# A change to a kernel

A Trainium2 kernel in raw Bass. Each change is traced through the code before it is run; then its result is given, and at the end why.

## The inputs

From the reference program:

~~~python
D_MODEL = 1024
BATCH = 1
SEQ = 2048
DEPTH = 1
HEAD_DIM = 64
N_Q_HEADS = 8
N_KV_HEADS = 2
GQA_GROUP = N_Q_HEADS // N_KV_HEADS
ATTN_WIDTH = N_Q_HEADS * HEAD_DIM
KV_WIDTH = N_KV_HEADS * HEAD_DIM
WINDOW = 128
BLOCK = 128
POOL_WIDTH = D_MODEL - ATTN_WIDTH
POOL_SIZES = (2, 4, 8, 16)
N_POOL_GROUPS = len(POOL_SIZES)
POOL_GROUP_DIM = POOL_WIDTH // N_POOL_GROUPS
IN_WIDTH = ATTN_WIDTH + 2 * KV_WIDTH + POOL_WIDTH
MIX_WIDTH = ATTN_WIDTH + POOL_WIDTH
N_BUCKETS = 32
MAX_DISTANCE = 128
D_FF = -(-8 * D_MODEL // (3 * 256)) * 256
PLE_DIM = 256
EPS = 1e-6
kernel_name = "hymba_swa_sink_pool_hybrid"
_drawn_inputs = setup_inputs
def setup_inputs(seed: int = 0) -> dict:
    key = jax.random.key(seed)
    ks = jax.random.split(key, 20)
    f32 = jnp.float32
    nrm = lambda k, shape, s: jax.random.normal(k, shape, f32) * s
    return {
        "x": nrm(ks[0], (BATCH, SEQ, D_MODEL), 1.0),
        "p": nrm(ks[1], (DEPTH, BATCH, SEQ, PLE_DIM), 1.0),
        "w_in": nrm(ks[2], (DEPTH, D_MODEL, IN_WIDTH), D_MODEL ** -0.5),
        "w_out": nrm(ks[3], (DEPTH, MIX_WIDTH, D_MODEL), MIX_WIDTH ** -0.5),
        "g_attn_norm": 1.0 + nrm(ks[4], (DEPTH, D_MODEL), 0.05),
        "g_q": 1.0 + nrm(ks[5], (DEPTH, HEAD_DIM), 0.05),
        "g_k": 1.0 + nrm(ks[6], (DEPTH, HEAD_DIM), 0.05),
        "attn_sinks": nrm(ks[7], (DEPTH, N_Q_HEADS), 1.0),
        "rel_bias": nrm(ks[8], (N_BUCKETS, N_Q_HEADS), 0.3),
        "w_pool": nrm(ks[9], (DEPTH, N_POOL_GROUPS, POOL_GROUP_DIM, POOL_GROUP_DIM), POOL_GROUP_DIM ** -0.5),
        "pool_scale": 1.0 + nrm(ks[10], (DEPTH, POOL_WIDTH), 0.1),
        "g_ffn_norm": 1.0 + nrm(ks[11], (DEPTH, D_MODEL), 0.05),
        "w_gate": nrm(ks[12], (DEPTH, D_MODEL, D_FF), D_MODEL ** -0.5),
        "w_up": nrm(ks[13], (DEPTH, D_MODEL, D_FF), D_MODEL ** -0.5),
        "w_down": nrm(ks[14], (DEPTH, D_FF, D_MODEL), D_FF ** -0.5),
        "g_ple_norm": 1.0 + nrm(ks[15], (DEPTH, D_MODEL), 0.05),
        "w_ple_gate": nrm(ks[16], (DEPTH, D_MODEL, D_MODEL), D_MODEL ** -0.5),
        "w_ple_proj": nrm(ks[17], (DEPTH, PLE_DIM, D_MODEL), PLE_DIM ** -0.5),
    }
def setup_inputs(seed=0):
    import zlib
    import numpy as np
    out = dict(_drawn_inputs(seed))
    spreads = {}
    factors = {'g_q': 8.0, 'g_k': 8.0, 'attn_sinks': 200.0, 'g_ple_norm': 7.747, 'rel_bias': 3.402}
    for name, (base, spread) in spreads.items():
        noise = np.random.default_rng([zlib.crc32(name.encode()), seed]).standard_normal(out[name].shape)
        drawn = base * np.exp(spread * noise) if base else spread * noise
        out[name] = __import__('jax').numpy.asarray(drawn.astype(out[name].dtype))
    for name, factor in factors.items():
        out[name] = (out[name] * factor).astype(out[name].dtype)
    return out
~~~

## The kernel

This version passes the check below. Parts that the changes do not touch are left out, as marked.

~~~python
import numpy as np
from contextlib import ExitStack
import concourse.bass as bass
from concourse import mybir
F32 = mybir.dt.float32
F32R = mybir.dt.float32r
BF16 = mybir.dt.bfloat16
ALU = mybir.AluOpType
ACT = mybir.ActivationFunctionType
AX = mybir.AxisListType
P = 128
HEAD_DIM = 64
NQ = 8
NKV = 2
PAIRS = NQ // NKV
QW = NQ * HEAD_DIM
KVW = NKV * HEAD_DIM
# ... lines 18 to 21 left out
CARRY = 16
N_BUCKETS = 32
MAX_DISTANCE = 128
EPS = 1e-6
MASKED = -1e30
BAND = 3 * P - 1
T = 512
NB = T // P
PANEL = 1024
KB = 1024
WIDE, ROWS, ROWS2, WRAW, WHI, WLO, STAGE, HNT, GAIN1, GAIN2, RING0, JUNK, SMALL = (
    96, 128, 144, 161, 169, 177, 185, 193, 197, 201, 205, 213, 217)
FPAIRS = 11
OPS = 7
# ... lines 36 to 41 stand in the diff
FIRST, FIFTH, SIXTH, THIRD, SEVENTH, SECOND, FOURTH = range(PRODUCTS)
ADDED_TO = ((0, 0), (1, 1), (0, 1), (0, 1), (1, 1), (0, 0), (1, 0))
# ... lines 44 to 79 left out
def build(nc, x, p, w_in, w_out, g_attn, g_q, g_k, sinks, rel_bias, w_pool, pool_scale, g_ffn,
          w_gate, w_up, w_down, g_ple, w_ple_gate, w_ple_proj, identity, onehot, edge, out):
    S, D = x.shape
    KC = D // P
    NT = S // T
# ... lines 85 to 90 stand in the diff
    with ctx:
        sbase = (nc.sbuf_base + 63) // 64 * 64
        def sb(name, shape, kb, dt=F32):
            return nc.alloc_sbuf_tensor_at(name, list(shape), dt, offset=sbase + int(kb * KB))
        def sem(name):
            return ctx.enter_context(nc.semaphore(name))
# ... lines 97 to 99 left out
        rel_rows = sb("rel_rows", [P, NQ, P], 16)
# ... lines 101 to 103 left out
        scores = sb("scores", [P, PAIRS, 2, 2 * P + 1], 48)
        bias = sb("bias", [P, PAIRS, 2, 2 * P], 56.0625)
        u = sb("u", [P, NPOOL, CARRY + T], 64.0625)
        sums = sb("sums", [P, 2 * (CARRY + T)], 72.3125)
        sum_a, sum_b = sums[:, 0:CARRY + T], sums[:, CARRY + T:2 * (CARRY + T)]
        gk = sb("gk", [P, KVW], 76.4375)
        gq = sb("gq", [P, KVW], HNT + 2)
        v_hi = sb("v_hi", [P, 2, KVW], RING0 + 2.5, F32R)
        v_lo = sb("v_lo", [P, 2, KVW], RING0 + 3.5, F32R)
        qT_hi = sb("qT_hi", [P, PAIRS, P], 76.9375, F32R)
        qT_lo = sb("qT_lo", [P, PAIRS, P], 78.9375, F32R)
        kT_lo = sb("kT_lo", [P, (NB + 1) * P], 80.9375, F32R)
# ... lines 116 to 119 left out
        kT_hi = sb("kT_hi", [P, (NB + 1) * P], RING0, F32R)
# ... lines 121 to 124 left out
        qkv0 = sb("qkv0", [P, NB, QKW + KVW], ROWS2)
        qk_sq = sb("qk_sq", [P, QKW], ROWS2 + 12)
# ... lines 127 to 132 stand in the diff
        g1 = sb("g1", [P, D], GAIN1)
        g2 = sb("g2", [P, D], GAIN2)
        squares = sb("squares", [P, D], JUNK, BF16)
        squares2 = sb("squares2", [P, D], GAIN1, BF16)
        onehot_sb = qkv0[0:N_BUCKETS + 1, 0, 0:3 * P]
# ... lines 138 to 146 left out
        ring_hi = [sb(f"ring{i}_hi", [P, 2, T], at, F32R) for i, at in enumerate((RING0, WRAW, WHI))]
        ring_lo = [sb(f"ring{i}_lo", [P, 2, T], at + 4, F32R)
                   for i, at in enumerate((RING0, WRAW, WHI))]
# ... lines 150 to 155 left out
        cg = sb("cg", [P, T], WLO)
        cu = sb("cu", [P, T], WLO + 2)
        th = sb("th", [P, T], WLO + 4)
        glu = sb("glu", [P, T], WLO + 6)
# ... lines 160 to 174 left out
        hn_hi = [sb("hn_hi_first", [P, KC, T], 0, F32R), sb("hn_hi_second", [P, KC, T], WRAW, F32R)]
        hn_lo = [sb("hn_lo_first", [P, KC, T], 16, F32R), sb("hn_lo_second", [P, KC, T], WLO, F32R)]
# ... lines 177 to 182 left out
        def sb_small(name, shape):
            at = small[0]
            small[0] += (int(np.prod(shape[1:])) * 4 + 31) // 32 * 32
            return nc.alloc_sbuf_tensor_at(name, list(shape), F32, offset=sbase + at)
        ident = sb_small("ident", [P, P])
        rel_sb = sb_small("rel_sb", [N_BUCKETS, NQ])
        edge_sb = sb_small("edge_sb", [P, NPOOL, CARRY])
        scale_sb = sb_small("scale_sb", [P, NPOOL])
        sink = sb_small("sink", [P, 2, PAIRS])
        neg_sink = sb_small("neg_sink", [P, 2, PAIRS])
# ... lines 193 to 195 left out
        minus_half = sb_small("minus_half", [P, 1])
# ... lines 197 to 202 left out
        assert sbase + small[0] <= nc.sbuf_usable_end, (sbase + small[0], nc.sbuf_usable_end)
# ... lines 204 to 220 stand in the diff
        n2T, n2_copied = sem("norm2_T"), sem("norm2_copied")
# ... lines 222 to 226 left out
        qkn_done, kcarried, vstaged, tqk, kstaged, qstaged, v_hi_done = (
            sem("qk_normalised"), sem("k_carried"), sem("v_staged"), sem("qk_T"),
            sem("k_staged"), sem("q_staged"), sem("v_hi"))
# ... lines 230 to 239 left out
        outp, out_added, h1_stored, h_landed = (
            sem("out_banks"), sem("out_added"), sem("h1_stored"), sem("h_landed"))
# ... lines 242 to 267 left out
        def ple_at(g):
            return ROW_PANELS + PLE_P * g
# ... lines 270 to 321 left out
        def ring_source(half, m):
            c = m // OPS
            blk, ta, tb = raws_of(half, c), t1_of(half, c), t2_of(half, c)
            return (blk[:, 0], blk[:, 2], tb[:, :, :], ta[:, :, :], blk[:, 1], tb[:, :, :],
# ... lines 326 to 345 stand in the diff
                    sp.dma_start(dst, src).then_inc(landed[i % 2], 16)
# ... lines 347 to 349 left out
            def z_panel(c):
                if c < 2:
                    return rows(w_in, 4 * c, 4 * c + 4, slice(QW, QW + 2 * KVW))
                if c < 6:
                    return rows(w_in, 2 * c - 4, 2 * c - 2, slice(0, QW))
                c0 = QW + 2 * KVW + (c - 6) * P
                return rows(w_in, 0, KC, slice(c0, c0 + P))
            def out_panel(c):
                e, r = c // 4, OUT_ORDER[c % 4]
                cols = slice(e * T, (e + 1) * T)
                if r < 2:
                    heads = w_out[0:QW, :].rearrange("(j c p) n -> j p c n", j=2, p=HEAD_DIM)
                    return [heads[j, :, 2 * r:2 * r + 2, cols] for j in range(2)]
                return rows(w_out, 2 * r, 2 * r + 2, cols)
# ... lines 364 to 380 left out
            def load_h(t, b):
# ... lines 382 to 384 left out
                    sp.wait_ge(qred, 16)
                else:
                    sp.wait_ge(xn_done, 4 * NORM2[t - 1] + 4)
                    sp.wait_ge(h1_stored, 64 * t)
                sp.dma_start(h_of(t)[:, b, :], x_block(t, b)).then_inc(h_landed, 16)
            def a_block(half, rows2, cols2):
                return hnT_d[half, rows2, :, 4 * cols2:4 * cols2 + 4].rearrange("p k i t -> p k (i t)")
            def load_a(half, which):
                if which == 0:
                    sp.wait_ge(n2_stored[0], 16 * 8 * (half + 1))
                    sp.wait_ge(n2_stored[1], 16 * 8 * (half + 1))
                    if half:
                        sp.wait_ge(panel_used, ple_at(1))
# ... lines 398 to 400 left out
                    dst, src = a21, a_block(half, 1, 0)
                elif which == 1:
                    sp.wait_ge(panel_used, ple_at(1) if half else Z_AT[3] + 18)
                    dst, src = a_raw[0], a_block(half, 0, 0)
                elif which == 2:
                    if half:
                        sp.wait_ge(panel_used, ple_at(1))
# ... lines 408 to 410 left out
                    dst, src = a_raw[5], a_block(half, 1, 1)
                else:
                    sp.wait_ge(panel_used, ple_at(1) if half else Z_AT[3] + 18)
                    dst, src = a_raw[1], a_block(half, 0, 1)
                sp.dma_start(dst[:, :, :], src).then_inc(a_landed[which], 16)
            def load_a12_again(half):
                sp.wait_ge(panel_used, ple_at(1) + PLE_P if half else ROW_PANELS)
# ... lines 418 to 420 left out
            def load_pair(half, c, blocks=(0, 1, 3, 2)):
# ... lines 422 to 426 left out
                elif c == 0:
                    sp.wait_ge(panel_used, ple_at(1) + 2)
# ... lines 429 to 446 left out
            def down_rows(ff, k, e):
                at = (FPAIRS * ff + k) * P
                return w_down[at:at + P, e * T:(e + 1) * T]
# ... lines 450 to 475 left out
            def load_third(half, k):
# ... lines 477 to 483 stand in the diff
            def load_fourth(half, k):
# ... lines 485 to 496 left out
            def load_p(g):
# ... lines 498 to 502 left out
                src = p.rearrange("(t b p) d -> t p b d", b=NB, p=P)
                for i in range(2):
                    sp.dma_start(p_rows[:, i, :, :], src[2 * (g // 2) + i, :, 2 * (g % 2):2 * (g % 2) + 2]
                                 ).then_inc(p_landed, 16)
            def late_half(half):
# ... lines 508 to 527 left out
                load(ple_at(ga), late_panel(0))
                load(ple_at(ga) + 1, late_panel(1))
                load_p(ga)
                for j in range(2, PLE_P):
                    load(ple_at(ga) + j, late_panel(j))
                    if j == 2:
                        load_p(gb)
                for j in range(PLE_P):
                    load(ple_at(gb) + j, late_panel(j))
# ... lines 537 to 540 left out
            for b in range(NB):
# ... lines 542 to 544 left out
                if b == 1:
                    load(Z_AT[0], z_panel(0))
            for c in range(10):
                if c:
                    load(Z_AT[0] + c, z_panel(c))
                if c in (2, 3):
                    for b in (2 * c - 4, 2 * c - 3):
# ... lines 552 to 558 stand in the diff
                        load_x_stage(2, c - 7)
# ... lines 560 to 566 stand in the diff
                        load_x_stage(3, 0)
                        load_x_stage(3, 1)
                    if t == 1 and 2 <= c < 6:
                        load_h(1, c - 2)
                    if t == 2 and c < 3:
                        load_h(2, c + 1)
# ... lines 573 to 579 stand in the diff
                if c == 4:
                    load_a(0, 2)
# ... lines 582 to 595 left out
        def _(pool):
            def powers(norm, b):
                n = 4 * norm + b
                pool.wait_ge(sumsq, n + 1)
                nc.gpsimd.tensor_scalar(out=ms[:, b:b + 1], in0=ss[:, b:b + 1], scalar1=1.0 / D,
                                        scalar2=EPS, op0=ALU.mult, op1=ALU.add).then_inc(ms_done, 1)
# ... lines 602 to 604 left out
                nc.gpsimd.tensor_tensor(rstd[:, b:b + 1], ms[:, b:b + 1], minus_half[:, :],
                                        ALU.pow).then_inc(rstd_done, 1)
            def squares_qk(s, b):
                n = 4 * s + b
                pool.wait_ge(kvcopied, n + 1)
                pool.wait_ge(qcopied, n + 1)
                if n:
# ... lines 612 to 617 stand in the diff
                nc.gpsimd.tensor_scalar(out=qms[:, b, :], in0=qss[:, b, :], scalar1=1.0 / HEAD_DIM,
                                        scalar2=EPS, op0=ALU.mult, op1=ALU.add).then_inc(qms_done, 1)
# ... lines 620 to 622 left out
                nc.gpsimd.tensor_tensor(qrs[:, b, :], qms[:, b, :],
                                        minus_half[:, :].to_broadcast([P, NQ + NKV]),
                                        ALU.pow).then_inc(qrs_done, 1)
            def sum_level(s, g, n):
# ... lines 627 to 630 left out
                if n == 0:
                    src = u[:, g, :]
# ... lines 633 to 635 left out
                else:
                    src = pair[(n - 1) % 2]
                    pool.wait_ge(level, before)
                nc.gpsimd.tensor_tensor(pair[n % 2][:, lo:], src[:, lo:],
                                        src[:, lo - step:CARRY + T - step],
                                        ALU.add).then_inc(level, 1)
            def pool_rest(s, g):
                pool.wait_ge(pool_hi, 4 * s + g + 1)
                nc.gpsimd.tensor_tensor(mix_of(s)[1][:, 4 + g, :], sum_a[:, CARRY:],
# ... lines 645 to 647 left out
                nc.gpsimd.tensor_copy(u[:, g, 0:CARRY], u[:, g, T:T + CARRY]).then_inc(u_carried, 1)
            def put_sink_back(n, c):
                pool.wait_ge(exped, n + 1)
                nc.gpsimd.tensor_copy(scores[:, c, :, 2 * P:], neg_sink[:, :, c:c + 1]
# ... lines 652 to 659 left out
            def hosted(kind, t, half):
                for s, k in hosted_steps(kind, t, half):
# ... lines 662 to 667 left out
            def out_rows(g, e, j):
                pool.wait_ge(ple_out, 8 * g + 4 * e + j + 1)
                t, b = late_block(g, j)
                dst = out.rearrange("(t b p) d -> t b p d", b=NB, p=P)[t, b, :, e * T:(e + 1) * T]
# ... lines 672 to 677 stand in the diff
                    if t in (0, 3):
                        if 12 <= half <= 15:
# ... lines 680 to 682 left out
                    hosted("z", t, half)
                    if t >= 2 and half in N2_AT:
# ... lines 685 to 690 stand in the diff
                        if 2 <= half <= 5:
                            squares_qk(t + 1, half - 2)
# ... lines 693 to 724 left out
            def late_half(half):
# ... lines 726 to 728 left out
                for g in (2 * half, 2 * half + 1):
# ... lines 730 to 744 stand in the diff
            pool.dma_start(edge_sb[:, :, :],
                           bass.AP(edge.tensor, edge.offset, [[0, P], [CARRY, NPOOL], [1, CARRY]])
# ... lines 747 to 749 left out
            pool.wait_ge(band_built, NQ)
            pool.dma_start(scratch[:, :].rearrange("h (p s) -> p h s", s=BAND),
                           band[:, :, :]).then_inc(band_stored, 16)
            for b in range(NB):
                powers(NORM1[1], b)
            pool.wait_ge(band_stored, 16)
            for j in range(2):
                pool.dma_start(bias[:, :, j, :], table(j)).then_inc(bias_landed, 16)
# ... lines 758 to 767 left out
        def _(act):
            def bcast(v, n):
# ... lines 770 to 778 stand in the diff
                if n:
# ... lines 780 to 782 left out
                nc.scalar.activation(junk[:, :], src, ACT.Square,
# ... lines 784 to 797 left out
            def copy_q(s, b):
                if s == 0 and b == 0:
                    act.wait_ge(band_banks, NQ)
                if b < HALF_SUMS:
                    act.wait_ge(zq, HALF_SUMS * s + b + 1)
                else:
                    act.wait_ge(panel_used, Z_AT[s] + 6)
                nc.scalar.activation(qkv_of(s)[:, b, 0:QW], bank[b][:, :], ACT.Copy).then_inc(qcopied, 1)
            def copy_u(s, g):
                act.wait_ge(panel_used, Z_AT[s] + 7 + g)
                if s:
                    act.wait_ge(u_carried, 4 * (s - 1) + g + 1)
                nc.scalar.activation(u[:, g, CARRY:], bank[g][:, :], ACT.Copy).then_inc(ucopied, 1)
            def stage_k(s, b):
# ... lines 812 to 818 stand in the diff
                                     ACT.Copy).then_inc(k_hi_done, 1)
# ... lines 820 to 826 left out
            def exps(n, c):
# ... lines 828 to 833 left out
                for j in range(2):
                    ins = nc.scalar.activation(scores[:, c, j, :], scores[:, c, j, :], ACT.Exp,
# ... lines 836 to 838 left out
            def normalise(n, c):
                act.wait_ge(rden_done, n + 1)
                for j in range(2):
                    ins = nc.scalar.activation(scores[:, c, j, 0:2 * P], scores[:, c, j, 0:2 * P], ACT.Copy,
# ... lines 843 to 886 left out
            def z_section(t):
                for half in range(20):
# ... lines 889 to 895 left out
                    if t == 1 and half == 0:
                        act.wait_ge(panel_used, Z_AT[1])
# ... lines 898 to 901 left out
                    if t == 0 and half == 1:
                        act.wait_ge(consts, CONSTS)
                        act.wait_ge(pool_consts, 32)
                        act.wait_ge(wp_landed, 16)
# ... lines 906 to 968 left out
            def ring_part_hi(half, m):
# ... lines 970 to 972 left out
                    act.wait_ge(raw_landed[c % 2][{0: 0, 1: 2, 6: 3}[o]], raw_count(half, c))
# ... lines 974 to 984 stand in the diff
                    act.wait_ge(panel_used, ROW_PANELS)
# ... lines 986 to 992 left out
            def tanh_of(m, src):
                if m:
                    act.wait_ge(gated, m)
                nc.scalar.activation(th[:, :], src, ACT.Tanh, scale=0.5).then_inc(tanhed, 1)
            def ffn_beat(half, c, o):
                q = FPAIRS * half + c
                n = OPS * q + o
                if o == 1:
# ... lines 1001 to 1003 left out
                    if second_start(half, c):
                        keep = p1_first
                        act.wait_ge(panel_used, ple_at(1) + PLE_P)
# ... lines 1007 to 1080 left out
            def p_hi_part(g, kk):
# ... lines 1082 to 1084 left out
                else:
                    act.wait_ge(panel_used, ple_at(g - 1) + 2)
                nc.scalar.activation(p_hi[:, kk, :], bank[(BS1, BS0)[g % 2][kk]][:, :],
                                     ACT.Copy).then_inc(pT_hi, 1)
            def copy_proj(g, e, b):
                if b < HALF_SUMS:
                    act.wait_ge(pp, 2 * HALF_SUMS * g + HALF_SUMS * e + b + 1)
                else:
                    act.wait_ge(panel_used, ple_at(g) + e + 1)
# ... lines 1094 to 1134 left out
            def ple_section(g):
# ... lines 1136 to 1144 left out
                for e in range(2):
# ... lines 1146 to 1164 left out
                    for b in range(NB):
                        if b < HALF_SUMS:
                            act.wait_ge(gt, 2 * HALF_SUMS * g + HALF_SUMS * e + b + 1)
                        else:
                            act.wait_ge(panel_used, i + 1)
# ... lines 1170 to 1175 left out
            def load_constants():
# ... lines 1177 to 1181 left out
                for dst, src in ((gq, g_q), (gk, g_k)):
                    act.dma_start(dst[:, :].rearrange("p (h d) -> p h d", d=HEAD_DIM),
                                  bass.AP(src.tensor, src.offset, [[0, P], [0, NKV], [1, HEAD_DIM]])
                                  ).then_inc(gqk_landed, 16)
                act.dma_start(wp_raw[:, :, :], w_pool.rearrange("g c d -> c g d")).then_inc(wp_landed, 16)
# ... lines 1187 to 1207 left out
                ple_section(2 * half + 1)
# ... lines 1209 to 1215 stand in the diff
                dve.wait_ge(nhi, n + 1)
                hi, lo = dst
                at = (slice(None), slice(4 * e, 4 * e + 4), slice(b * P, (b + 1) * P))
                nc.vector.tensor_tensor(lo[at], psum[:, :].rearrange("p (k t) -> p k t", k=4),
                                        hi[at].bitcast(F32), ALU.subtract).then_inc(nlo, 1)
            def scale_rows(norm, b, dst, src, gain):
                dve.wait_ge(rstd_done, 4 * norm + b + 1)
                nc.vector.scalar_tensor_tensor(out=dst, in0=src, scalar=rstd[:, b:b + 1],
                                               in1=gain[:, :], op0=ALU.mult,
                                               op1=ALU.mult).then_inc(xn_done, 1)
# ... lines 1226 to 1235 left out
            def normalise2_last(b):
                if b < 2:
                    dve.wait_ge(n2T, 24)
                else:
                    dve.wait_ge(panel_used, ROW_PANELS)
                scale_rows(NORM2[3], b, normed_last(b), h_last[:, b, :], g2)
            def copy_kv(s, b):
                if b < HALF_SUMS:
                    dve.wait_ge(zkv, HALF_SUMS * s + b + 1)
                else:
                    dve.wait_ge(panel_used, Z_AT[s] + 2)
# ... lines 1247 to 1256 left out
            def qk_normalise(s, b):
# ... lines 1258 to 1262 left out
                nc.vector.tensor_tensor(
                    qkn[:, 0:QW].rearrange("p (c j d) -> p c j d", j=2, d=HEAD_DIM), q,
                    qrs[:, b, 0:NQ].rearrange("p (j c) -> p c j", j=2).unsqueeze(3).to_broadcast(
                        [P, PAIRS, 2, HEAD_DIM]), ALU.mult)
                for j in range(NKV):
                    cols = slice(QW + j * HEAD_DIM, QW + (j + 1) * HEAD_DIM)
                    last = nc.vector.scalar_tensor_tensor(
                        out=qkn[:, cols], in0=qkv_of(s)[:, b, cols], scalar=qrs[:, b, NQ + j:NQ + j + 1],
                        in1=gk[:, j * HEAD_DIM:(j + 1) * HEAD_DIM], op0=ALU.mult, op1=ALU.mult)
                last.then_inc(qkn_done, 1)
            def carry_k(s):
                if s:
                    dve.wait_ge(logits, 16 * s)
                    dve.wait_ge(kstaged, 4 * s)
                    nc.vector.tensor_copy(kT_hi[:, 0:P], kT_hi[:, NB * P:(NB + 1) * P])
                    nc.vector.tensor_copy(kT_lo[:, 0:P], kT_lo[:, NB * P:(NB + 1) * P]
                                          ).then_inc(kcarried, 1)
            def stage_k(s, b):
                n = 4 * s + b
                dve.wait_ge(k_hi_done, n + 1)
                if b == 0:
# ... lines 1284 to 1290 stand in the diff
            def stage_q(s, b):
# ... lines 1292 to 1296 left out
            def stage_v(s, b):
# ... lines 1298 to 1301 left out
                nc.vector.tensor_copy(v_hi[:, n % 2, :], v).then_inc(v_hi_done, 1)
                dve.wait_ge(v_hi_done, n + 1)
                nc.vector.tensor_tensor(v_lo[:, n % 2, :], v, v_hi[:, n % 2, :].bitcast(F32),
# ... lines 1305 to 1311 left out
            def softmax_in(n, c, first):
# ... lines 1313 to 1318 left out
                for j in range(2):
                    ins = nc.vector.tensor_tensor_reduce(
                        out=scores[:, c, j, first:2 * P], in0=logits_at(j, c)[:, first:],
# ... lines 1322 to 1330 left out
            def attention_rest(s, n, b, c):
                if c % 2:
                    dve.wait_ge(attn_hi, n // 2 + 1)
                    hi, lo = mix_of(s)
                    for j in range(2):
                        at = (head_rows(j), slice(c - 1, c + 1), bass.ts(b, P))
                        last = nc.vector.tensor_tensor(lo[at], attended(j), hi[at].bitcast(F32), ALU.subtract)
                    last.then_inc(attn_lo, 1)
            def pool_mean(s, g):
                dve.wait_ge(level, 10 * s + (g + 1) * (g + 2) // 2)
                if s == 0:
                    nc.vector.tensor_tensor(sum_a[:, CARRY:2 * CARRY], sum_a[:, CARRY:2 * CARRY],
                                            edge_sb[:, g, :], ALU.mult).then_inc(edged, 1)
                    dve.wait_ge(edged, g + 1)
                nc.vector.scalar_tensor_tensor(out=sum_a[:, CARRY:], in0=sum_a[:, CARRY:],
                                               scalar=1.0 / POOL_SIZES[g], in1=u[:, g, CARRY:],
                                               op0=ALU.mult, op1=ALU.subtract).then_inc(pooled, 1)
# ... lines 1348 to 1370 left out
            def hosted(kind, t, half, panel):
                if QK0_AT.get((kind, t)) == half:
                    s = {"z": 0 if t == 1 else 3, "o": t + 1}[kind]
# ... lines 1374 to 1376 left out
                for n, (s, k) in enumerate(hosted_steps(kind, t, half)):
                    attention_step(s, k, panel if n == 0 else None)
            def pool_y_rest(s, g):
                dve.wait_ge(y_hi, 4 * s + g + 1)
                hi, lo = mix_of(s)
                nc.vector.scalar_tensor_tensor(out=lo[:, 4 + g, :], in0=pool_bank(s, g)[:, :],
                                               scalar=scale_sb[:, g:g + 1],
                                               in1=hi[:, 4 + g, :].bitcast(F32), op0=ALU.mult,
                                               op1=ALU.subtract).then_inc(y_lo, 1)
            def add_out(t, e, b):
                if b < HALF_SUMS:
                    dve.wait_ge(outp, 2 * HALF_SUMS * t + HALF_SUMS * e + b + 1)
                else:
                    dve.wait_ge(panel_used, OUT_AT[t] + 4 * e + 4)
                if t:
                    dve.wait_ge(h_landed, 64 * t)
                v = h_of(t)[:, b, e * T:(e + 1) * T]
                nc.vector.tensor_tensor(v, bank[b][:, :], v,
                                        ALU.add).then_inc(out_added, 1)
# ... lines 1396 to 1419 stand in the diff
                    if t == 0 and half == 0:
# ... lines 1421 to 1428 left out
                    if half in Z_SPLIT_AT[t > 0] and not late:
                        split(Z_AT[t] + Z_SPLIT_AT[t > 0][half])
                    if t == 0 and half == 1:
                        constants()
                    if t == 0 and 4 <= half < 12:
                        n = half - 4
                        dve.wait_ge(band_banks, n + 1)
                        nc.vector.tensor_copy(band[:, n, :], bank[4 + n % 4][:, 0:BAND]
                                              ).then_inc(band_built, 1)
# ... lines 1438 to 1453 left out
                if t == 0:
                    dve.wait_ge(bias_landed, 32)
# ... lines 1456 to 1489 left out
            def t_sum(half, c, i):
                q = FPAIRS * half + c
                blk, ta, tb = raws_of(half, c), t1_of(half, c), t2_of(half, c)
                if i == 0:
# ... lines 1494 to 1498 left out
                    elif c == 0:
                        dve.wait_ge(panel_used, ROW_PANELS)
# ... lines 1501 to 1540 left out
            def hidden(m, gate, up):
# ... lines 1542 to 1544 left out
                nc.vector.scalar_tensor_tensor(out=glu[:, :], in0=th[:, :], scalar=1.0, in1=gate,
                                               op0=ALU.add, op1=ALU.mult).then_inc(gated, 1)
# ... lines 1547 to 1708 left out
            def ple_section(g):
# ... lines 1710 to 1717 left out
                for e in range(2):
# ... lines 1719 to 1741 left out
                    for b in range(NB):
# ... lines 1743 to 1746 left out
                        nc.vector.scalar_tensor_tensor(out=buf[:, :], in0=buf[:, :], scalar=1.0,
                                                       in1=proj[second][:, b, e * T:(e + 1) * T], op0=ALU.add,
                                                       op1=ALU.mult).then_inc(ple_mul, 1)
                        dve.wait_ge(ple_mul, n + 1)
                        v = h2[second][:, b, e * T:(e + 1) * T]
                        nc.vector.scalar_tensor_tensor(out=v, in0=buf[:, :], scalar=0.5, in1=v,
                                                       op0=ALU.mult, op1=ALU.add).then_inc(ple_out, 1)
                    if g == 1 and e == 0:
                        a_sums(1, 2)
            def out_section(t):
                for half in range(16):
# ... lines 1758 to 1791 left out
                    hosted("o", t, half, OUT_AT[t] + half // 2 + 1 if due and late else None)
# ... lines 1793 to 1816 left out
                ple_section(2 * half + 1)
# ... lines 1818 to 1827 stand in the diff
                    if before is not None:
# ... lines 1829 to 1833 left out
                    for kk, k in enumerate(ks):
                        cols = slice(kk * width, (kk + 1) * width)
                        wh, wl = panel_hi(i)[:, cols], panel_lo(i)[:, cols]
# ... lines 1837 to 1841 left out
                if part == 1:
# ... lines 1843 to 1849 stand in the diff
                    cols = slice(k * P, (k + 1) * P)
                    wh, wl = panel_hi(i)[:, cols], panel_lo(i)[:, cols]
# ... lines 1852 to 1854 left out
                if part == 1:
                    ins.then_inc(panel_used, 1)
                elif rows_free:
                    ins.then_inc(features_half_read, 1)
            def transpose_rows(src, dst, e, signal):
                for k in range(4):
                    c = (4 * e + k) * P
                    ins = nc.tensor.transpose(dst[:, k * P:(k + 1) * P], src[:, c:c + P], ident[:, :])
# ... lines 1863 to 1891 left out
            def transpose_probs(s, k):
# ... lines 1893 to 1897 left out
                for part in range(2):
                    for j in range(2):
                        at = (2 * part + j) * P
# ... lines 1901 to 1903 left out
            def attend(n, c):
# ... lines 1905 to 1913 left out
                for part in range(2):
                    at = (n // 4 + 1 + part) % 2
# ... lines 1916 to 1941 left out
            def put_off(kind, t, half):
                if half == 0:
                    kind, t, half = ("o", t - 2, 16) if kind == "z" else ("z", t + 1, 20)
# ... lines 1945 to 1976 left out
            def z_section(t):
                at = Z_AT[t]
                for half in range(20):
# ... lines 1980 to 1982 left out
                    if c < 2:
# ... lines 1984 to 2000 left out
                        rows_half(at + c, part, wide_hi, wide_lo, range(4 * c, 4 * c + 4), (0, 1, 2, 3),
                                  c == 0, c == 1, zkv, free, width=2 * KVW,
                                  behind_first=put_off("z", t, half))
                    elif c < 6:
                        rows_half(at + c, part, wide_hi, wide_lo, (2 * c - 4, 2 * c - 3), (0, 1, 2, 3),
                                  c == 2, c == 5, zq, lambda b: pe.wait_ge(kvcopied, 4 * t + b + 1),
                                  behind_first=put_off("z", t, half))
                    else:
# ... lines 2009 to 2012 left out
                        features_half(at + c, part, wide_hi, wide_lo, bank[c - 6],
                                      put_off("z", t, half), t == 0 and half == 17)
# ... lines 2015 to 2021 stand in the diff
                        mm(bank[4 + n % 4][:, 0:3 * P], rel_rows[0:N_BUCKETS + 1, n, :],
                           onehot_sb[:, :], start=True, stop=True).then_inc(band_banks, 1)
                    if t == 0 and half in (15, 16):
                        for b in (2 * half - 30, 2 * half - 29):
                            pe.wait_ge(band_built, 4 + b + 1)
# ... lines 2027 to 2048 left out
            def out_section(t):
                at = OUT_AT[t]
# ... lines 2051 to 2270 left out
    by = dict(zip(arrays, aps))
# ... lines 2272 to 2277 left out
~~~

## The check

Each version is built for the chip and then run in the instruction-level simulator with its race detector on. The run must end, and the outputs must be finite and agree with the reference within bounds. A version can fail by a data race, a semaphore race, a deadlock, NaN or inf, wrong values, a read of memory that it has not written, or a refusal by the build. The simulator fills memory that was never written with NaN and refuses most reads of bytes that still belong to an earlier tile.

## Change 1, to the kernel above

~~~diff
--- before.py
+++ after.py
@@ -36,6 +36,7 @@
 Z_AT = {0: 0, 1: 10, 2: 28, 3: 46}
 OUT_AT = {0: 20, 1: 38, 2: 56, 3: 64}
 ROW_PANELS = 72
+KEPT_FROM, SPLIT_END, SLOTS_W = 10, 28, 3
 PLE_P = 10
 PRODUCTS, SLOTS = 7, 4
 STEPS_D = PRODUCTS * FPAIRS
@@ -85,6 +86,7 @@
     KP = w_ple_proj.shape[0] // P
     scratch = nc.dram_tensor("band_rows", (NQ, P * BAND), F32, kind="Internal")
     h1_d = nc.dram_tensor("h1_rows", (NT, NB, P, D), F32, kind="Internal")
+    w_split = nc.dram_tensor("w_split", (SPLIT_END - KEPT_FROM, 2, P, PANEL), F32, kind="Internal")
     hnT_d = nc.dram_tensor("ffn_in_T", (2, 2, P, KC, 2, T // 2), F32, kind="Internal")
     hid_d = nc.dram_tensor("hidden_T", (2, 2, 2, FPAIRS, P, T), F32, kind="Internal")
     ctx = ExitStack()
@@ -127,6 +129,7 @@
         raw = sb("raw", [P, 2, PANEL], WRAW)
         w_hi = sb("w_hi", [P, 2, PANEL], WHI, F32R)
         w_lo = sb("w_lo", [P, 2, PANEL], WLO, F32R)
+        w_parts = [sb(f"w_parts{i}", [P, 2, PANEL], at, F32R) for i, at in enumerate((WRAW, WHI, WLO))]
         stage = sb("stage", [P, 2, D], STAGE)
         hnT = sb("hnT", [P, 2, 4, P], HNT)
         wp_raw = sb("wp_raw", [P, NPOOL, P], HNT)
@@ -204,17 +207,17 @@
         bank = [ctx.enter_context(nc.psum_tensor(f"bank{i}", [P, T], F32)) for i in range(8)]
         ident_landed, gain_landed, consts, pool_consts = (
             sem("ident_landed"), sem("gain1_landed"), sem("consts_landed"), sem("sinks_edges_landed"))
-        gqk_landed, wp_landed, gk_done = sem("gqk_landed"), sem("wp_landed"), sem("key_gains")
+        gqk_landed, wp_landed = sem("gqk_landed"), sem("wp_landed")
         first_x = [sem(f"x_of_two_tiles_block{b}") for b in range(NB)]
         x_landed = [sem("x_landed_even"), sem("x_landed_odd")]
-        half_ready, zeroed, mask_row, masked = (
-            sem("half_ready"), sem("zeroed"), sem("mask_row"), sem("no_keys_masked"))
-        rel_ready, band_banks, band_built, band_stored, bias_landed, neg_sinked = (
-            sem("rel_ready"), sem("band_banks"), sem("band_built"), sem("band_stored"),
-            sem("bias_landed"), sem("neg_sink"))
+        constants_set, constants_made = sem("constants_set"), sem("constants_made")
+        band_banks, band_built, band_stored, bias_landed = (
+            sem("band_banks"), sem("band_built"), sem("band_stored"), sem("bias_landed"))
         wp_hi_done, wp_lo_done = sem("wp_hi_done"), sem("wp_lo_done")
         landed = [sem("panel_landed_even"), sem("panel_landed_odd")]
         hi_done, lo_done, panel_used = sem("panel_hi"), sem("panel_lo"), sem("panel_used")
+        parts_stored = [sem("parts_stored_even"), sem("parts_stored_odd")]
+        parts_landed = [sem(f"parts_landed{i}") for i in range(SLOTS_W)]
         sumsq, ms_done, rstd_done, xn_done, nT = (
             sem("sumsq"), sem("mean_square"), sem("rstd_done"), sem("normalised"), sem("norm_T"))
         nhi, nlo, features_half_read = sem("norm_hi"), sem("norm_lo"), sem("first_chunks_read")
@@ -326,20 +329,46 @@
                     blk[:, 3])[m % OPS]
         def normed_last(b):
             return stage[:, b, :] if b < 2 else stage_late[:, b - 2, :]
+        def has_parts(i):
+            return SPLIT_END <= i < ROW_PANELS
+        def split_of(i):
+            return min(i, SPLIT_END) + max(i - ROW_PANELS, 0)
+        def parts_slot(i):
+            return (i - SPLIT_END) % SLOTS_W
         def panel_raw(i):
             return (raw if i < ROW_PANELS else raw2)[:, i % 2, :]
         def panel_hi(i):
+            if has_parts(i):
+                return w_parts[parts_slot(i)][:, 0, :]
             return (w_hi if i < ROW_PANELS else w2_hi)[:, i % 2, :]
         def panel_lo(i):
+            if has_parts(i):
+                return w_parts[parts_slot(i)][:, 1, :]
             return (w_lo if i < ROW_PANELS else w2_lo)[:, i % 2, :]
         block = ctx.enter_context(nc.Block())
         @block.sync
         def _(sp):
+            def store_parts(i):
+                sp.wait_ge(lo_done, i + 1)
+                for part, src in enumerate((panel_hi(i), panel_lo(i))):
+                    sp.dma_start(w_split[i - KEPT_FROM, part], src.bitcast(F32)
+                                 ).then_inc(parts_stored[i % 2], 16)
+            def load_z(t, c):
+                if t < 2:
+                    load(Z_AT[t] + c, z_panel(c))
+                elif t == 2 and c == 0:
+                    store_parts(SPLIT_END - 2)
+                    store_parts(SPLIT_END - 1)
+            def load_out(t, c):
+                if t == 0:
+                    load(OUT_AT[t] + c, out_panel(c))
             def load(i, halves):
                 if i in (ple_at(0), ple_at(0) + 1, ple_at(2), ple_at(2) + 1):
                     sp.wait_ge(sums4, FPAIRS * ((i - ROW_PANELS) // (2 * PLE_P) + 1))
                 elif i >= 2:
-                    sp.wait_ge(lo_done, i - 1)
+                    sp.wait_ge(lo_done, split_of(i) - 1)
+                if KEPT_FROM <= i - 2 < SPLIT_END:
+                    store_parts(i - 2)
                 for part, src in enumerate(halves):
                     n = src.shape[1]
                     dst = panel_raw(i)[64 * part:64 * part + 64].rearrange("p (k n) -> p k n", k=n)
@@ -477,7 +506,7 @@
                 if k < 4:
                     sp.wait_ge(product, 2 * OPS * FPAIRS * (half + 1))
                     if half:
-                        sp.wait_ge(lo_done, ple_at(2))
+                        sp.wait_ge(lo_done, split_of(ple_at(2)))
                 else:
                     sp.wait_ge(sums4, FPAIRS * half + k - 3)
                 sp.dma_start(a12[k % 4][:, :], hid_of(half, 0, 1, k)).then_inc(a12_in[k // 2 % 2], 16)
@@ -552,7 +581,7 @@
                         sp.dma_start(x1[:, b, :], x_block(1, b)).then_inc(first_x[b], 16)
             for t in range(NT - 1):
                 for c in range(10):
-                    load(Z_AT[t + 1] + c, z_panel(c))
+                    load_z(t + 1, c)
                     if t and c == 3:
                         store_h1(t - 1)
                     if t == 0 and c in (7, 8):
@@ -560,7 +589,7 @@
                     if t == 2 and c >= 9:
                         load_h(2, 0)
                 for c in range(8):
-                    load(OUT_AT[t] + c, out_panel(c))
+                    load_out(t, c)
                     if t < 2 and c >= 6:
                         load_x_stage(t + 2, c - 4)
                     if t == 1 and c == 1:
@@ -573,7 +602,7 @@
                     if t == 2 and 3 <= c < 7:
                         load_h(3, c - 3)
             for c in range(8):
-                load(OUT_AT[3] + c, out_panel(c))
+                load_out(3, c)
                 if c == 3:
                     load_a(0, 0)
                     load_a(0, 1)
@@ -612,6 +641,21 @@
                     pool.wait_ge(qred, n)
                 nc.gpsimd.tensor_tensor(qk_sq[:, :], qkv_of(s)[:, b, 0:QKW], qkv_of(s)[:, b, 0:QKW],
                                         ALU.mult).then_inc(qsq, 1)
+            def load_parts(i):
+                kept = (10 + i - OUT_AT[1] if OUT_AT[1] <= i < Z_AT[3] else i - Z_AT[2] if i < Z_AT[3] else
+                        i - Z_AT[3] if i < OUT_AT[2] else 10 + (i - OUT_AT[2]) % 8)
+                if i == SPLIT_END:
+                    pool.wait_ge(lo_done, SPLIT_END)
+                elif i < SPLIT_END + SLOTS_W:
+                    pool.wait_ge(panel_used, SPLIT_END)
+                    for parity in range(2):
+                        pool.wait_ge(parts_stored[parity], 16 * (SPLIT_END - KEPT_FROM))
+                else:
+                    pool.wait_ge(panel_used, i - SLOTS_W + 1)
+                pool.wait_ge(parts_stored[kept % 2], 32 * (kept // 2 + 1))
+                for part in range(2):
+                    pool.dma_start(w_parts[parts_slot(i)][:, part, :], w_split[kept, part]
+                                   ).then_inc(parts_landed[parts_slot(i)], 16)
             def powers_qk(s, b):
                 n = 4 * s + b
                 pool.wait_ge(qred, n + 1)
@@ -672,6 +716,10 @@
                 pool.dma_start(dst, h2[g % 2][:, j, e * T:(e + 1) * T]).then_inc(out_stored, 16)
             def z_section(t):
                 for half in range(20):
+                    if t == 2 and half == 0:
+                        load_parts(Z_AT[2] + 1)
+                    if t >= 2 and half % 2 == 0:
+                        load_parts(Z_AT[t] + half // 2 + 2)
                     if t >= 2:
                         for b in N2_SQUARES_AT.get(half, ()):
                             powers(NORM2[t - 2], b)
@@ -685,6 +733,10 @@
                         store_n2(t - 2, *N2_AT[half])
             def out_section(t):
                 for half in range(16):
+                    if t == 0 and half == 14:
+                        load_parts(Z_AT[2])
+                    if t and half % 2 == 0 and OUT_AT[t] + half // 2 + 2 < ROW_PANELS:
+                        load_parts(OUT_AT[t] + half // 2 + 2)
                     if t < 2:
                         if half in (0, 1):
                             powers(NORM1[t + 2], half)
@@ -730,15 +782,15 @@
                     for e in range(2):
                         for j in range(NB):
                             out_rows(g, e, j)
-            nc.gpsimd.memset(minus_half[:, :], -0.5).then_inc(half_ready, 1)
-            pool.wait_ge(half_ready, 1)
-            nc.gpsimd.memset(rel_rows[N_BUCKETS:N_BUCKETS + 1, :, :], MASKED).then_inc(mask_row, 1)
-            pool.wait_ge(mask_row, 1)
-            nc.gpsimd.memset(kT_hi[:, 0:P].bitcast(F32), 0.0).then_inc(zeroed, 1)
-            nc.gpsimd.memset(kT_lo[:, 0:P].bitcast(F32), 0.0).then_inc(zeroed, 1)
-            nc.gpsimd.memset(v_hi[:, :, :].bitcast(F32), 0.0).then_inc(zeroed, 1)
-            nc.gpsimd.memset(v_lo[:, :, :].bitcast(F32), 0.0).then_inc(zeroed, 1)
-            nc.gpsimd.memset(u[:, :, 0:CARRY], 0.0).then_inc(zeroed, 1)
+            nc.gpsimd.memset(minus_half[:, :], -0.5).then_inc(constants_set, 1)
+            pool.wait_ge(constants_set, 1)
+            nc.gpsimd.memset(rel_rows[N_BUCKETS:N_BUCKETS + 1, :, :], MASKED).then_inc(constants_set, 1)
+            pool.wait_ge(constants_set, 2)
+            nc.gpsimd.memset(kT_hi[:, 0:P].bitcast(F32), 0.0).then_inc(constants_set, 1)
+            nc.gpsimd.memset(kT_lo[:, 0:P].bitcast(F32), 0.0).then_inc(constants_set, 1)
+            nc.gpsimd.memset(v_hi[:, :, :].bitcast(F32), 0.0).then_inc(constants_set, 1)
+            nc.gpsimd.memset(v_lo[:, :, :].bitcast(F32), 0.0).then_inc(constants_set, 1)
+            nc.gpsimd.memset(u[:, :, 0:CARRY], 0.0).then_inc(constants_set, 1)
             pool.dma_start(sink[:, :, :],
                            bass.AP(sinks.tensor, sinks.offset, [[0, P], [PAIRS, 2], [1, PAIRS]])
                            ).then_inc(pool_consts, 16)
@@ -770,9 +822,13 @@
                 return v.rearrange("(o n) -> o n", o=1).to_broadcast([P, n])
             act.dma_start(g1[:, :], bcast(g_attn, D)).then_inc(gain_landed, 16)
             def split(i):
-                act.wait_ge(landed[i % 2], 32 * (i // 2) + 32)
+                if has_parts(i):
+                    return
+                act.wait_ge(landed[i % 2], 32 * (split_of(i) // 2) + 32)
                 if i >= 2:
                     act.wait_ge(panel_used, i - 1)
+                if KEPT_FROM <= i - 2 < SPLIT_END:
+                    act.wait_ge(parts_stored[i % 2], 32 * ((i - 2 - KEPT_FROM) // 2 + 1))
                 nc.scalar.activation(panel_hi(i), panel_raw(i), ACT.Copy).then_inc(hi_done, 1)
             def sum_squares(norm, b, src, junk):
                 n = 4 * norm + b
@@ -812,7 +868,7 @@
                 n = 4 * s + b
                 act.wait_ge(tqk, 2 * n + 1)
                 if n == 0:
-                    act.wait_ge(zeroed, 5)
+                    act.wait_ge(constants_set, 7)
                 elif b == 0:
                     act.wait_ge(kcarried, s)
                 nc.scalar.activation(kT_hi[:, (b + 1) * P:(b + 2) * P], bank[5][:, 0:P],
@@ -974,11 +1030,11 @@
                 else:
                     act.wait_ge(t_done, 4 * q + {2: 2, 3: 1, 4: 3, 5: 4}[o])
                 if m == 0 and half:
-                    act.wait_ge(lo_done, ple_at(1) + PLE_P)
+                    act.wait_ge(lo_done, split_of(ple_at(1) + PLE_P))
                 elif m == 0:
                     act.wait_ge(a_sum, 3)
                 elif m == 1:
-                    act.wait_ge(lo_done, ROW_PANELS)
+                    act.wait_ge(panel_used, ROW_PANELS - 1)
                     if half:
                         act.wait_ge(panel_used, ple_at(1) + PLE_P)
                 elif m == 2:
@@ -1209,7 +1265,9 @@
         @block.vector
         def _(dve):
             def split(i):
-                dve.wait_ge(hi_done, i + 1)
+                if has_parts(i):
+                    return
+                dve.wait_ge(hi_done, split_of(i) + 1)
                 nc.vector.tensor_tensor(panel_lo(i), panel_raw(i), panel_hi(i).bitcast(F32),
                                         ALU.subtract).then_inc(lo_done, 1)
             def norm_lo(n, psum, dst, e, b):
@@ -1284,7 +1342,7 @@
                     if s:
                         dve.wait_ge(kcarried, s)
                     else:
-                        dve.wait_ge(zeroed, 5)
+                        dve.wait_ge(constants_set, 7)
                 cols = slice((b + 1) * P, (b + 2) * P)
                 nc.vector.tensor_tensor(kT_lo[:, cols], bank[5][:, 0:P], kT_hi[:, cols].bitcast(F32),
                                         ALU.subtract).then_inc(kstaged, 1)
@@ -1396,24 +1454,23 @@
             def constants():
                 dve.wait_ge(consts, CONSTS)
                 dve.wait_ge(pool_consts, 32)
-                dve.wait_ge(mask_row, 1)
+                dve.wait_ge(constants_set, 2)
                 nc.vector.tensor_copy(rel_rows[0:N_BUCKETS, :, :],
                                       rel_sb[:, :].unsqueeze(2).to_broadcast([N_BUCKETS, NQ, P])
-                                      ).then_inc(rel_ready, 1)
+                                      ).then_inc(constants_made, 1)
                 nc.vector.tensor_scalar(out=neg_sink[:, :, :], in0=sink[:, :, :], scalar1=-1.0, scalar2=None,
-                                        op0=ALU.mult).then_inc(neg_sinked, 1)
+                                        op0=ALU.mult).then_inc(constants_made, 1)
                 dve.wait_ge(gqk_landed, 32)
                 nc.vector.scalar_tensor_tensor(out=gk[:, :], in0=gk[:, :], scalar=HEAD_DIM ** -0.5,
-                                               in1=gq[:, :], op0=ALU.mult, op1=ALU.mult).then_inc(gk_done, 1)
-                nc.vector.memset(scores[:, :, :, 0:P], -MASKED).then_inc(masked, 1)
+                                               in1=gq[:, :], op0=ALU.mult, op1=ALU.mult).then_inc(constants_made, 1)
+                nc.vector.memset(scores[:, :, :, 0:P], -MASKED).then_inc(constants_made, 1)
                 dve.wait_ge(wp_hi_done, 1)
                 nc.vector.tensor_tensor(wp_lo[:, :, :], wp_raw[:, :, :], wp_hi[:, :, :].bitcast(F32),
                                         ALU.subtract).then_inc(wp_lo_done, 1)
-                dve.wait_ge(neg_sinked, 1)
+                dve.wait_ge(constants_made, 2)
                 nc.vector.tensor_copy(scores[:, :, :, 2 * P:].rearrange("p c j o -> p j c o"),
-                                      neg_sink[:, :, :].unsqueeze(3)).then_inc(masked, 1)
-                dve.wait_ge(gk_done, 1)
-                dve.wait_ge(masked, 2)
+                                      neg_sink[:, :, :].unsqueeze(3)).then_inc(constants_made, 1)
+                dve.wait_ge(constants_made, 5)
             def z_section(t):
                 for half in range(20):
                     late = bool(hosted_steps("z", t, half))
@@ -1818,10 +1875,15 @@
         @block.tensor
         def _(pe):
             mm = nc.tensor.matmul
+            def panel_ready(i):
+                if has_parts(i):
+                    pe.wait_ge(parts_landed[parts_slot(i)], 32 * ((i - SPLIT_END) // SLOTS_W + 1))
+                else:
+                    pe.wait_ge(lo_done, split_of(i) + 1)
             def rows_half(i, part, xh, xl, ks, banks, first, last, signal, free=None, width=T,
                           behind_first=None, before=None):
                 if part == 0:
-                    pe.wait_ge(lo_done, i + 1)
+                    panel_ready(i)
                 for b in (2 * part, 2 * part + 1):
                     if b % 2 and behind_first is not None:
                         behind_first()
@@ -1843,7 +1905,7 @@
                     ins.then_inc(panel_used, 1)
             def features_half(i, part, xh, xl, dst, behind_first=None, rows_free=False):
                 if part == 0:
-                    pe.wait_ge(lo_done, i + 1)
+                    panel_ready(i)
                 for k in range(4 * part, 4 * part + 4):
                     if k % 4 == 2 and behind_first is not None:
                         behind_first()
@@ -2015,7 +2077,7 @@
                     if t == 0 and 3 <= half < 11:
                         n = half - 3
                         if n == 0:
-                            pe.wait_ge(rel_ready, 1)
+                            pe.wait_ge(constants_made, 1)
                             pe.wait_ge(nlo, 8)
                         if n >= 4:
                             pe.wait_ge(band_built, n - 3)
~~~

### Trace

1. Hunks in order.
- Constants KEPT_FROM=10, SPLIT_END=28, SLOTS_W=3.
- New DRAM `w_split` [18,2,128,1024] F32.
- `w_parts`: three F32R tiles of 8 KiB at WRAW, WHI, WLO.
- Semaphores: seven set-up ones dropped, `constants_set`, `constants_made`, two `parts_stored` and three `parts_landed` added.
- Helpers `has_parts`, `split_of`, `parts_slot`; `panel_hi`/`panel_lo` choose `w_parts` for 28..71.
- SP: `store_parts`, `load_z`, `load_out`; `load` counts by `split_of`; `load_third` recounted.
- Pool: `load_parts`, called in z and out sections; memset semaphores merged.
- ACT and DVE `split` return for panels 28..71 and recount; ACT ring waits changed; DVE constants merged.
- PE: `panel_ready`, and a `constants_made` wait for the band.

2. Which weights return? Panels are z 0..9, 10..19, out 20..27, z 28..37, out 38..45, z 46..55, out 56..63 and 64..71. Stored index is i-10, so 0..9 are z and 10..17 are out. In `load_parts`, i=28 gives 0, 37 gives 9, 38 gives 10, 45 gives 17, 46 gives 0, 55 gives 9, 56 gives 10, 64 gives 10+8%8=10, 71 gives 17. The mapping holds.

3. Is every kept panel stored? `load(i)` stores i-2 for i=12..27, so 10..25. `load_z(2,0)` stores 26 and 27. `load_z` for t=1 and `load_out` for t=0 still call `load` on 10..27. Eighteen stores, nine per parity, 9*32=288, equal to the `16 * (SPLIT_END - KEPT_FROM)` wait.

4. Can `split(i)` overwrite parts while a store reads them? For i=12, ACT waits `parts_stored[0]` at 32*((12-2-10)//2+1)=32; for 26, 32*(14//2+1)=256, the eighth even store (panel 24). DVE's lo follows `hi_done`. So the store of i+2 cannot begin until the store of i is full, because it waits `lo_done` for i+2. Only the two DMAs of one panel share the semaphore in flight, and waits use multiples of 32. The Trainium skill's warning about two in-flight DMAs filling each other's count is met: no wait asks for half of a pair.

5. Are the SBUF slots free? The regions are 161..169, 169..177, 177..185 KiB: exactly raw, w_hi, w_lo. Panel 28 goes to slot 0, old raw, after `lo_done` 28; every raw read is over, since lo 27 follows hi 27. Panels 29 and 30 go over w_hi and w_lo after `panel_used` 28 and both `parts_stored` at 288, so PE and the store DMAs are finished. Panel 31, slot 0, waits `panel_used` 31-3+1=29: panel 28 used. Panel 71, slot 1, waits 69: panel 68, (68-28)%3=1, used. Closed by `pool.wait_ge(panel_used, i - SLOTS_W + 1)`.

6. Is each panel loaded once and awaited correctly? Out section 0, half 14: 28. z 2, half 0: 29 and 30; then up to 39 at half 18. Out 1: 40..47. z 3: 48..57. Out 2: 58..65. Out 3: 66..71 through the `< ROW_PANELS` test. PE waits for 28: slot 0 at 32; 31: 64; 70: 32*(42//3+1)=480. Refill of a slot is behind PE's use, so `parts_landed` is serial.

7. Is the read of DRAM behind its write? Each load waits `parts_stored[kept%2]` at 32*(kept//2+1). Kept 17 asks for 288 on the odd one. By step 4 the counts arrive panel by panel. DMA completion order is not relied on; the full counts are.

8. Are the DMAs legal? The store reads `src.bitcast(F32)` into F32 from SP: no cast. The load writes F32R from F32, which is a cast; the Trainium skill allows casting only on DMAs issued from GpSimd, and `pool.dma_start` issues it. The values were already written as F32R, so rounding them again should change nothing. Each part is 4 KiB per partition over 128 partitions, and PE slices `[:, cols]` as before.

9. Recounted semaphores. `split_of(72)`=28: `landed[0]` wait 32*14+32=480, after 14 even loads plus this one. `hi_done` 29. `load(74)`: `lo_done` 29, so panel 72 is split. `split_of(92)`=48, for `ple_at(2)` and for `ple_at(1)+PLE_P`. PE for 72 waits 29. Parity is kept because 72 and 28 are both even. No printed wait keeps an old number.

10. Ring buffers. `ring1` lies at WRAW, slot 0. Its last panel is 70 since 42%3=0. The new wait `panel_used` 71 means panel 70 is read. `ring2` at WHI is slot 1, last panel 71; `m == 2` waits `panel_used` ROW_PANELS. The `cg` group at WLO is slot 2, last panel 69. Its own waits are partly left out, but w_lo formerly lasted through panel 71, so its demand became weaker.

11. Can Pool block the machine? At out 0 half 14 it waits `lo_done` 28. Split 27 needs `panel_used` 26, which PE reaches after panel 25, halves 10 and 11. The DVE gate `OUT_AT[t] + half // 2 + 1` fits a split one panel ahead, at half 12; the split call itself is left out. At z 2 half 0 Pool waits `panel_used` 28, the end of out 0, and the last stores, which SP issues when `lo_done` reaches 28. Later, at even half h, Pool waits for PE to finish the panels before the current one: i=30+h/2 asks for 28+h/2. PE needs for that only panels already loaded, plus Pool work of earlier halves as the printed schedules suggest. No printed cycle appears.

12. SP no longer paces itself on 28..71. Do row loads run too early? `load_h` waits `xn_done` and `h1_stored` 64*t, or `qred` 16, itself; `store_h1(t-1)` precedes it in SP order (z loop c==3, then out loop c==2 for t=1, c==9 for t=2). `load_a` prints its own `n2_stored` and `panel_used` 64 waits. The waits in `load_x_stage` are left out; this is the one unseen point where a lost implicit wait could matter.

13. Merged set-up semaphores. Pool waits 1, then 2, before the five last memsets, so DVE's wait for 2 covers exactly the -0.5 and the mask row. `constants_set` 7 covers all. On DVE, increments run rel_rows 1, neg_sink 2, gk 3, memset 4, sinks 5. The Trainium skill calls VectorE strict FIFO, so PE's wait for 1 means rel_rows, and DVE's wait for 2 means neg_sink before it is copied. `constants_made` 5 includes gk and both score writes, replacing both removed waits. Seven semaphores go and seven come, so that budget is unchanged.

14. Weighing: no fault is certain on any schedule. The riskiest new access is the load of panels 29 and 30 over w_hi and w_lo while stores and PE might read them; it is closed by `pool.wait_ge(panel_used, SPLIT_END)` with both `parts_stored` at 288. What remains is `load_x_stage` without the old pacing, and a Pool wait meeting an unseen schedule. The forecast is a pass.

Verdict before the run: it passes the check (chance of passing: 82 in 100).

### Result

The version failed with a semaphore race.

~~~text
SemaphoreRace: DVE (I-7102) waits for semaphore $184 h_landed >= 128, which can be met by SP (I-394) (incremented it to 80), SP (I-397) (incremented it to 96), SP (I-400) (incremented it to 112), SP (I-403) (incremented it to 128) and also by SP (I-407) (incremented it to 144), SP (I-411) (incremented it to 160), SP (I-415) (incremented it to 176), SP (I-419) (incremented it to 192): on hardware the wait may pass after either.
~~~

## Trying a fix

The printed DVE wait for `h_landed` 128 is `64 * t` in `add_out` with t = 2. Each `load_h` adds 16: tile 1 ends at 64, the four loads of tile 2 give 80, 96, 112 and 128, and those of tile 3 (I-407 to I-419) give 144 to 192. Tile 3 loads into other rows, and SP issues them right behind `load_h(2, 3)`. `load_out(t, c)` now does nothing for t = 2, so the `lo_done` waits between these loads are gone. The tile 3 increments follow neither the DVE wait nor the counted landings; part of tile 2 plus part of tile 3 can make 128. SP needs tile 2's full count first. A wait in `load_h` supplies it and leaves the kept panels alone; tile 2 gets the same guard against tile 1's wait for 64.

~~~diff
--- before.py
+++ after.py
@@ -416,4 +416,6 @@
                     sp.wait_ge(xn_done, 4 * NORM2[t - 1] + 4)
                     sp.wait_ge(h1_stored, 64 * t)
+                if t > 1 and b == 0:
+                    sp.wait_ge(h_landed, 64 * (t - 1))
                 sp.dma_start(h_of(t)[:, b, :], x_block(t, b)).then_inc(h_landed, 16)
             def a_block(half, rows2, cols2):
~~~

With SP past 128 before the first load of tile 3, each increment from 144 on follows all that the DVE wait counts. SP waits only for its own earlier DMAs, so no cycle arises, and no total changes. The remaining risk is a second lost ordering: the left-out waits of `load_x_stage`, `store_h1` and the late loads may also have leaned on the dropped pacing, and this message may have hidden it. Chance of passing: 77 in 100.

The patched version passed the check.

The run confirms that SP's wait for tile 2's full count removes the race; it does not test the guard for tile 2 apart, and the patched version was not run on a chip. The patch cures the fault and keeps the change whole. It gives up the overlap of tile 3's row loads with the landing of tile 2's. That tile 3 loads into other rows rests partly on left-out lines. Three lines of `load_h` are left out too, so the printed code does not show every wait before tile 3's loads; that none of them supplied the missing order rests on the message.

## Why change 1 failed

An increment that a `>=` wait did not count is safe if it is ordered after the wait or after all the increments that the wait counted. The message shows neither order here. The printed lines do not show what ordered them before: `load(OUT_AT[2] + 3)` waited for `lo_done` 58, which alone does not prove tile 2 landed. A chip could therefore add rows of `x` that have not landed; that outcome was not run.

The trace in hindsight. Step 12 reached the place and went wrong. It asked whether row loads run too early and closed on "`load_h` waits `xn_done` and `h1_stored` 64*t, or `qred` 16, itself". The printed waits concern earlier use of buffers; none of them counts `h_landed`. The trace never counted that semaphore, though the increment of 16 in `load_h` and the wait for `64 * t` in `add_out` were both printed. Listing the totals tile by tile, with `load_out` returning at once, would have shown two groups in flight on one semaphore.

Step 4 raised that very warning, but for `parts_stored` only. Step 12's order of `store_h1(t-1)` before `load_h` holds. Step 12 then named `load_x_stage` as the one point where a lost wait could matter, and step 14 repeated it; that was the wrong place. The trace named no second fault.

To carry over. When a change removes loads that paced a DMA queue, recount every semaphore that the remaining DMAs on that queue share across tiles, and check that each group has landed in full, or that its wait has passed, before the next group is issued. A wait that frees the destination buffer need not do this.
